# Placement of the per-block sum of TensorE and VectorE tap products in the conformer depthwise convolution

A Trainium2 kernel in raw Bass, reviewed for correctness before it was run.

## The reference

~~~python
import math
import jax, jax.numpy as jnp
from jax import lax
import numpy as np
D_MODEL = 1024
BATCH = 1
SEQ = 512
DEPTH = 4
CHUNK = 64
N_META = 16
N_MIXERS = 3
N_POOL_LAYERS = (DEPTH + 2) // 3
N_DIFF_LAYERS = (DEPTH + 1) // 3
N_CONV_LAYERS = DEPTH // 3
POOL_WINDOWS = (2, 4, 8, 16)
POOL_GROUP = D_MODEL // len(POOL_WINDOWS)
DA_HEADS = 8
DA_HEAD_DIM = D_MODEL // (2 * DA_HEADS)
Q_BLOCK = 128
REL_BUCKETS = 32
REL_MAX_DIST = 128
CONV_WIDTH = 31
FFN_HIDDEN = ((8 * D_MODEL + 3 * 256 - 1) // (3 * 256)) * 256
RMS_EPS = 1e-6
LN_EPS = 1e-5
SUBLN_EPS = 1e-5
kernel_name = 'hybrid_pool_diffattn_conformer_trunk'
def rmsnorm(x, g, eps=RMS_EPS):
    xf = x.astype(jnp.float32)
    y = xf * lax.rsqrt(jnp.mean(xf * xf, axis=-1, keepdims=True) + eps)
    return (y * g.astype(jnp.float32)).astype(x.dtype)
def layernorm(x, g, b, eps=LN_EPS):
    xf = x.astype(jnp.float32)
    mu = jnp.mean(xf, axis=-1, keepdims=True)
    var = jnp.mean(jnp.square(xf - mu), axis=-1, keepdims=True)
    y = (xf - mu) * lax.rsqrt(var + eps)
    return (y * g.astype(jnp.float32) + b.astype(jnp.float32)).astype(x.dtype)
def chunk_id(pos):
    return jnp.where(pos < N_META, 0, 1 + (pos - N_META) // CHUNK)
def t5_bucket(rel):
    half = REL_BUCKETS // 2
    max_exact = half // 2
    offset = jnp.where(rel > 0, half, 0)
    n = jnp.abs(rel)
    log_ratio = jnp.log(jnp.maximum(n, 1).astype(jnp.float32) / max_exact) / math.log(REL_MAX_DIST / max_exact)
    large = jnp.minimum(max_exact + (log_ratio * (half - max_exact)).astype(jnp.int32), half - 1)
    return offset + jnp.where(n < max_exact, n, large)
def trailing_mean(xg, win):
    L = xg.shape[1]
    cs0 = jnp.pad(jnp.cumsum(xg.astype(jnp.float32), axis=1), ((0, 0), (1, 0), (0, 0)))
    lagged = jnp.pad(cs0, ((0, 0), (win, 0), (0, 0)))[:, 1:L + 1]
    count = jnp.minimum(jnp.arange(1, L + 1), win).astype(jnp.float32)[None, :, None]
    return (cs0[:, 1:] - lagged) / count
def pool_mixer(h, w, b, scale):
    B_, L, _ = h.shape
    groups = []
    for g, win in enumerate(POOL_WINDOWS):
        hg = h[..., g * POOL_GROUP:(g + 1) * POOL_GROUP]
        groups.append(trailing_mean(hg, win).astype(h.dtype) - hg)
    pooled = jnp.stack(groups, axis=2)
    mixed = jnp.einsum('blgc,gcd->blgd', pooled, w).reshape(B_, L, D_MODEL)
    return (mixed + b) * scale
def diff_attention(h, w_qkv, w_o, lq1, lk1, lq2, lk2, subln_g, rel_bias_table, lam_init):
    B_, L, _ = h.shape
    q, k, v = jnp.split(h @ w_qkv, 3, axis=-1)
    Lp = -(-L // Q_BLOCK) * Q_BLOCK
    pad = ((0, 0), (0, Lp - L), (0, 0))
    q = jnp.pad(q, pad).reshape(B_, Lp, DA_HEADS, 2, DA_HEAD_DIM)
    k = jnp.pad(k, pad).reshape(B_, Lp, DA_HEADS, 2, DA_HEAD_DIM)
    v = jnp.pad(v, pad).reshape(B_, Lp, DA_HEADS, 2 * DA_HEAD_DIM)
    f32 = jnp.float32
    lam = (jnp.exp(jnp.sum(lq1.astype(f32) * lk1.astype(f32)))
           - jnp.exp(jnp.sum(lq2.astype(f32) * lk2.astype(f32))) + lam_init)
    key_pos = jnp.arange(Lp, dtype=jnp.int32)
    key_chunk = chunk_id(key_pos)
    n_blk = Lp // Q_BLOCK
    qb = q.reshape(B_, n_blk, Q_BLOCK, DA_HEADS, 2, DA_HEAD_DIM).transpose(1, 0, 2, 3, 4, 5)
    scale = DA_HEAD_DIM ** -0.5
    def one_block(args):
        qi, blk = args
        q_pos = blk * Q_BLOCK + jnp.arange(Q_BLOCK, dtype=jnp.int32)
        s = jnp.einsum('bqhcd,bkhcd->bhcqk', qi, k).astype(f32) * scale
        bias = rel_bias_table.astype(f32)[t5_bucket(key_pos[None, :] - q_pos[:, None])]
        s = s + bias.transpose(2, 0, 1)[None, :, None]
        mask = key_chunk[None, :] <= chunk_id(q_pos)[:, None]
        p = jax.nn.softmax(jnp.where(mask, s, -jnp.inf), axis=-1)
        wts = p[:, :, 0] - lam * p[:, :, 1]
        return jnp.einsum('bhqk,bkhe->bqhe', wts.astype(v.dtype), v)
    o = lax.map(one_block, (qb, jnp.arange(n_blk, dtype=jnp.int32)))
    o = o.transpose(1, 0, 2, 3, 4).reshape(B_, Lp, DA_HEADS, 2 * DA_HEAD_DIM)[:, :L]
    o = rmsnorm(o, subln_g, SUBLN_EPS) * (1.0 - lam_init)
    return o.reshape(B_, L, D_MODEL) @ w_o
def conformer_conv(h, w_in, b_in, dw_w, dw_b, ln_g, ln_b, w_out, b_out):
    a, gate = jnp.split(h @ w_in + b_in, 2, axis=-1)
    u = a * jax.nn.sigmoid(gate)
    u = jnp.pad(u, ((0, 0), (CONV_WIDTH - 1, 0), (0, 0)))
    u = lax.conv_general_dilated(u, dw_w[:, None, :], window_strides=(1,), padding='VALID',
                                 dimension_numbers=('NWC', 'WIO', 'NWC'),
                                 feature_group_count=D_MODEL) + dw_b
    u = jax.nn.silu(layernorm(u, ln_g, ln_b))
    return u @ w_out + b_out
def swiglu_ffn(h, w_gate, w_up, w_down):
    return (jax.nn.silu(h @ w_gate) * (h @ w_up)) @ w_down
def _normal(k, shape, scale):
    return jax.random.normal(k, shape, jnp.float32) * scale
def setup_inputs(seed: int = 0) -> dict:
    key = jax.random.key(seed)
    ks = jax.random.split(key, 32)
    D, F = D_MODEL, FFN_HIDDEN
    return {
        'x': _normal(ks[0], (BATCH, SEQ, D), 1.0),
        'meta_tokens': _normal(ks[1], (N_META, D), 1.0),
        'norm_mix_g': 1.0 + _normal(ks[2], (DEPTH, D), 0.05),
        'norm_ffn_g': 1.0 + _normal(ks[3], (DEPTH, D), 0.05),
        'final_norm_g': 1.0 + _normal(ks[4], (D,), 0.05),
        'rel_bias_table': _normal(ks[5], (REL_BUCKETS, DA_HEADS), 0.5),
        'pool_w': _normal(ks[6], (N_POOL_LAYERS, len(POOL_WINDOWS), POOL_GROUP, POOL_GROUP), POOL_GROUP ** -0.5),
        'pool_b': _normal(ks[7], (N_POOL_LAYERS, D), 0.02),
        'pool_scale': 0.5 + _normal(ks[8], (N_POOL_LAYERS, D), 0.05),
        'attn_w_qkv': _normal(ks[9], (N_DIFF_LAYERS, D, 3 * D), D ** -0.5),
        'attn_w_o': _normal(ks[10], (N_DIFF_LAYERS, D, D), D ** -0.5),
        'attn_lambda_q1': _normal(ks[11], (N_DIFF_LAYERS, DA_HEAD_DIM), 0.1),
        'attn_lambda_k1': _normal(ks[12], (N_DIFF_LAYERS, DA_HEAD_DIM), 0.1),
        'attn_lambda_q2': _normal(ks[13], (N_DIFF_LAYERS, DA_HEAD_DIM), 0.1),
        'attn_lambda_k2': _normal(ks[14], (N_DIFF_LAYERS, DA_HEAD_DIM), 0.1),
        'attn_subln_g': 1.0 + _normal(ks[15], (N_DIFF_LAYERS, 2 * DA_HEAD_DIM), 0.05),
        'conv_w_in': _normal(ks[16], (N_CONV_LAYERS, D, 2 * D), D ** -0.5),
        'conv_b_in': _normal(ks[17], (N_CONV_LAYERS, 2 * D), 0.02),
        'conv_dw_w': _normal(ks[18], (N_CONV_LAYERS, CONV_WIDTH, D), CONV_WIDTH ** -0.5),
        'conv_dw_b': _normal(ks[19], (N_CONV_LAYERS, D), 0.02),
        'conv_ln_g': 1.0 + _normal(ks[20], (N_CONV_LAYERS, D), 0.05),
        'conv_ln_b': _normal(ks[21], (N_CONV_LAYERS, D), 0.02),
        'conv_w_out': _normal(ks[22], (N_CONV_LAYERS, D, D), D ** -0.5),
        'conv_b_out': _normal(ks[23], (N_CONV_LAYERS, D), 0.02),
        'ffn_w_gate': _normal(ks[24], (DEPTH, D, F), D ** -0.5),
        'ffn_w_up': _normal(ks[25], (DEPTH, D, F), D ** -0.5),
        'ffn_w_down': _normal(ks[26], (DEPTH, F, D), F ** -0.5),
    }
def reference(x, meta_tokens, norm_mix_g, norm_ffn_g, final_norm_g, rel_bias_table,
              pool_w, pool_b, pool_scale,
              attn_w_qkv, attn_w_o, attn_lambda_q1, attn_lambda_k1, attn_lambda_q2, attn_lambda_k2, attn_subln_g,
              conv_w_in, conv_b_in, conv_dw_w, conv_dw_b, conv_ln_g, conv_ln_b, conv_w_out, conv_b_out,
              ffn_w_gate, ffn_w_up, ffn_w_down):
    B_ = x.shape[0]
    meta = jnp.broadcast_to(meta_tokens[None].astype(x.dtype), (B_, N_META, D_MODEL))
    h = jnp.concatenate([meta, x], axis=1)
    for i in range(DEPTH):
        mixer, j = i % N_MIXERS, i // N_MIXERS
        y = rmsnorm(h, norm_mix_g[i])
        if mixer == 0:
            y = pool_mixer(y, pool_w[j], pool_b[j], pool_scale[j])
        elif mixer == 1:
            lam_init = 0.8 - 0.6 * math.exp(-0.3 * i)
            y = diff_attention(y, attn_w_qkv[j], attn_w_o[j], attn_lambda_q1[j], attn_lambda_k1[j],
                               attn_lambda_q2[j], attn_lambda_k2[j], attn_subln_g[j], rel_bias_table, lam_init)
        else:
            y = conformer_conv(y, conv_w_in[j], conv_b_in[j], conv_dw_w[j], conv_dw_b[j],
                               conv_ln_g[j], conv_ln_b[j], conv_w_out[j], conv_b_out[j])
        h = h + y
        h = h + swiglu_ffn(rmsnorm(h, norm_ffn_g[i]), ffn_w_gate[i], ffn_w_up[i], ffn_w_down[i])
    return rmsnorm(h[:, N_META:], final_norm_g)
_drawn_inputs = setup_inputs
def setup_inputs(seed=0):
    import zlib
    import numpy as np
    out = dict(_drawn_inputs(seed))
    spreads = {}
    factors = {'conv_b_in': 6.062, 'conv_dw_b': 3.624, 'conv_ln_b': 6.416, 'conv_b_out': 4.35}
    for name, (base, spread) in spreads.items():
        noise = np.random.default_rng([zlib.crc32(name.encode()), seed]).standard_normal(out[name].shape)
        drawn = base * np.exp(spread * noise) if base else spread * noise
        out[name] = __import__('jax').numpy.asarray(drawn.astype(out[name].dtype))
    for name, factor in factors.items():
        out[name] = (out[name] * factor).astype(out[name].dtype)
    return out
~~~

## The kernel before

This version passed the check below.

Parts that the change does not touch are left out, as marked.

~~~python
import math
from contextlib import ExitStack
import numpy as np
import concourse.bass as bass
from concourse import mybir
F32 = mybir.dt.float32
F32R = mybir.dt.float32r
I32 = mybir.dt.int32
ALU = mybir.AluOpType
ACT = mybir.ActivationFunctionType
ds = bass.ds
P = 128
D = 1024
SEQ = 512
META = 16
TOK = META + SEQ
HALF = TOK // 2
NB = D // P
NF = 2816 // P
HEADS = 8
HEAD_DIM = 64
BUCKETS = 32
MAX_DIST = 128
CHUNK = 64
TAPS = 31
TENSOR_TAPS = 13
UPAD = TAPS - 1
WINDOWS = (2, 4, 8, 16)
PADW = META + TOK
QT = SEQ // P
RMS_EPS, LN_EPS, SUBLN_EPS = 1e-6, 1e-5, 1e-5
LAM_INIT = 0.8 - 0.6 * math.exp(-0.3 * 1)
SLOT = 1024
SLOTS = 4
DOWN_SPLIT = (6, 6, 5, 5)
MASKED = -1e30
LOWEST = -3e38
RSQRT_SEED = 0x5F3759DF
REL0 = -(TOK - 1)
REL_N = P - REL0
REL_PITCH = 656
# ... lines 42 to 44 left out
ROWS = 64
(R_POOL0, R_FFN0, R_ATTN, R_FFN1, R_CONV, R_LN, R_FFN2, R_POOL3, R_FFN3, R_FINAL) = range(10)
SUMS_BY_TENSOR = (R_POOL0, R_LN)
(H_IN, H_POOL0, H_FFN0, H_ATTN, H_FFN1, H_CONV, H_FFN2, H_POOL3, H_FFN3) = range(9)
def t5_bucket(rel):
    half, exact = BUCKETS // 2, BUCKETS // 4
    n = abs(rel)
    if n >= exact:
        ratio = np.log(np.float32(n) / np.float32(exact)) / np.float32(math.log(MAX_DIST / exact))
        n = min(exact + int(np.float32(ratio * np.float32(half - exact))), half - 1)
    return n + (half if rel > 0 else 0)
def bucket_runs():
    runs = []
    for i in range(REL_N):
        b = t5_bucket(REL0 + i)
        if runs and runs[-1][2] == b:
            runs[-1][1] += 1
        else:
# ... lines 63 to 82 left out
class Placer:
    def __init__(self, nc, offset, end):
        self.nc, self.offset, self.end = nc, offset, end
    def __call__(self, name, shape, dt=F32):
        tensor = self.nc.alloc_sbuf_tensor_at(name, shape, dt, offset=self.offset)
        self.offset += -(-4 * int(np.prod(shape[1:])) // 32) * 32
        assert self.offset <= self.end, (name, self.offset - self.end)
        return tensor
class Memory:
    def __init__(self, nc, ctx):
# ... lines 93 to 95 left out
        ctx.enter_context(nc.sbuf_tensor("arena", [P, words], F32))
# ... lines 97 to 267 left out
def wait(eng, sem, value):
    if not (isinstance(value, int) and value <= 0):
        eng.wait_ge(sem, value)
def pool_sums(r):
    return sum(x not in SUMS_BY_TENSOR for x in range(r))
def turn_number(h, what):
    if isinstance(h, int) and h == 1:
        return {"v": 0, "w0": 1, "w1": 2, "w2": 3}[what]
    if isinstance(h, int) and h == HEADS + 1:
        return 6 * h - 8 + {"w3": 0, "o": 1}[what]
    return h * 6 + ({"w3": 0, "v": 1, "o": 2, "w0": 3, "w1": 4, "w2": 5}[what] - 8)
def wt_at(j):
    return P * (j * (j + 1) // 2)
def trunk(nc, a, out):
# ... lines 282 to 284 left out
    with ctx:
        m = Memory(nc, ctx)
        s = Semaphores(lambda name: ctx.enter_context(nc.semaphore(name)))
        raw_in = [ctx.enter_context(nc.semaphore(f"raw_in{i}")) for i in range(SLOTS)]
        ps = ctx.enter_context(nc.psum_tensor("ps", [P, 8, 512], F32))
        rel_dram = nc.dram_tensor("rel_scratch", [HEADS, P, REL_PITCH], F32, kind="Internal").ap()
# ... lines 291 to 439 left out
        def _(pe):
            def chunk(bank, half, slot, col, x_hi, x_lo, begin, end):
                for w, xs in ((m.w_hi, (x_hi, x_lo)), (m.w_lo, (x_hi,))):
                    for n, x in enumerate(xs):
                        for hf in range(2):
                            mm = pe.matmul(ps[:, bank + hf, 0:half], w[:, slot, col:col + P], x(hf),
                                           start=begin and w is m.w_hi and n == 0, stop=end and w is m.w_lo)
                return mm
            def operand(t, k, t0, half):
# ... lines 449 to 468 left out
            def pool_layer(name, r, hn):
# ... lines 470 to 475 left out
                for g in range(4):
# ... lines 477 to 489 left out
                    mm.then_inc(s.tile_used, 1)
            def convolve(c, par):
                pe.wait_ge(s.taps_ready, c + 1)
                pe.wait_ge(s.u_lo_ready, c + 1)
                for tap in range(TENSOR_TAPS):
                    for n, (w, u) in enumerate(((m.tap_hi, m.u_hi), (m.tap_hi, m.u_lo), (m.tap_lo, m.u_hi))):
                        for hf in range(2):
                            mm = pe.matmul(ps[:, 4 * par + 2 + hf, 0:HALF], w[:, par, tap, :],
                                           u[:, par, tap + hf * HALF:tap + (hf + 1) * HALF],
                                           start=tap == 0 and n == 0, stop=tap == TENSOR_TAPS - 1 and n == 2)
                mm.then_inc(s.conv_done, 1)
            def pair_layer(name, n, e0, r, yn, hn, t0, half, conv=False):
                tile0 = first[name]
                def pairs(i, head):
                    for par in range(2):
                        base = 4 * par
                        if head:
                            pe.wait_ge(s.h_ready, NB * hn + 7 + par)
                        else:
                            pe.wait_ge(s.pairs_read, i * 2 + (e0 + par - 1))
                        for c in range(2):
                            t = tile0 + 2 * par + c
                            if conv and c == 1 and not head:
                                pe.wait_ge(s.cv_ready, i * 2 + (par - 1))
                            if head and par == 1 and c == 1:
                                pe.wait_ge(s.rstd_ready, r + 1)
                            pe.wait_ge(s.lo_ready, i * 4 + (t + 1))
                            for k in range(NB):
                                if head and par == 0 and c == 0:
                                    pe.wait_ge(s.y_ready, NB * yn + k + 1)
                                mm = chunk(base + 2 * c, half, t % SLOTS, k * P, operand(m.y_hi, k, t0, half),
                                           operand(m.y_lo, k, t0, half), k == 0, k == NB - 1)
                            mm.then_inc(s.tile_used, 1)
                            if head and par == 0:
                                if c == 0:
                                    pe.wait_ge(s.h_ready, NB * (hn + 1))
                                    sum_tokens(r)
                                else:
                                    spread_rstd(r)
                        if conv and not (head and par == 0):
                            convolve(i * 2 + (par - 1), 1 - par)
                pairs(0, True)
                with pe.Fori(1, n // 2) as i:
# ... lines 533 to 535 left out
            def out_layer(name, hn, x_hi, x_lo, split, per_round, ready, ready0, entry, t0=0, half=HALF):
                tile0 = first[name]
                per = per_round * len(split)
                def round_of(i, head):
                    for g in range(per_round):
                        base = 4 * (g % 2)
                        if head and g < 2:
                            pe.wait_ge(*entry[g])
                        else:
                            pe.wait_ge(s.h_ready, i * per_round + (NB * hn + g - 1))
                        k = 0
                        for c, n in enumerate(split):
                            t = tile0 + g * len(split) + c
                            pe.wait_ge(s.lo_ready, i * per + (t + 1))
                            for kk in range(n):
                                if head and g == 0:
                                    pe.wait_ge(ready, ready0 + k + 1)
                                mm = chunk(base, half, t % SLOTS, kk * P, operand(x_hi, k, t0, half),
# ... lines 554 to 564 left out
            def project(h, c, k0, k1):
                head = isinstance(h, int) and h == 0
                tile0 = first["attn"]
                if k0 == 0:
                    if head and c == 0:
                        pe.wait_ge(s.h_ready, NB * H_FFN0 + 7)
                    elif c == 2:
                        pe.wait_ge(s.qkv_read, h * 3 + 1)
                    elif not head:
                        pe.wait_ge(s.qkv_read, h * 3)
                for k in range(k0, k1):
                    t = tile0 + (c if c < 2 else 2 + k // 4)
                    kk = k if c < 2 else k % 4
                    if kk == 0:
                        pe.wait_ge(s.lo_ready, h * 4 + (t + 1))
                    if head and c == 0:
                        pe.wait_ge(s.y_ready, NB * 1 + k + 1)
                    mm = chunk((0, 2, 0)[c], HALF, t % SLOTS, kk * P, operand(m.y_hi, k, 0, HALF),
# ... lines 583 to 603 left out
            def weights_times_v(h):
                for j in range(QT + 1):
# ... lines 606 to 611 left out
                    for n, (hi, lo, vi, rows) in enumerate(parts):
                        for x, (w, v) in enumerate(((hi, m.v_hi), (lo, m.v_hi), (hi, m.v_lo))):
                            mm = pe.matmul(o, w, v[0:rows, vi, :], start=n == 0 and x == 0,
                                           stop=n == len(parts) - 1 and x == 2)
                mm.then_inc(s.pv_done, 1)
            def turn_rows(rows, meta):
# ... lines 618 to 622 left out
            def attention_step(h, proj, mid, old):
# ... lines 624 to 643 left out
                if proj:
                    project(h, 0, 6, 8)
                    if isinstance(h, int) and h == 0:
                        pe.wait_ge(s.h_ready, NB * (H_FFN0 + 1))
                        sum_tokens(R_ATTN)
# ... lines 649 to 670 left out
                if proj:
                    project(h, 1, 6, 8)
                    if isinstance(h, int) and h == 0:
                        spread_rstd(R_ATTN)
                if mid:
# ... lines 676 to 755 left out
        def _(act):
# ... lines 757 to 775 left out
            def rounds(name, groups, per_group, n_rounds, epilogue, peel=False):
# ... lines 777 to 783 left out
                if peel:
                    one(0, False)
                with act.Fori(int(peel), n_rounds - 1) as i:
                    one(i, False)
                one(n_rounds - 1, True)
# ... lines 789 to 889 left out
            def conv_gate(c):
                act.wait_ge(s.pairs_read, c + (2 * NF + 1))
                act.activation(m.cv_sig[:, :], m.cv_gate[:, :], ACT.Sigmoid, bias=vec_col(ROW_CONV_IN + 1, c))\
                   .then_inc(s.sig_ready, 1)
                par = conv_parity[0] % 2
                conv_parity[0] += 1
                act.wait_ge(s.u_ready, c + 1)
                wait(act, s.conv_done, c - 1)
                act.activation(m.u_hi[:, par, :], m.cv_u[:, :], ACT.Copy).then_inc(s.u_hi_ready, 1)
                for tap in range(TENSOR_TAPS):
                    for dst, w in ((m.tap_hi, m.vec_hi), (m.tap_lo, m.vec_lo)):
                        e = act.activation(dst[:, par, tap, :], m.ident[:, :], ACT.Copy,
                                           scale=w[:, ds(c * ROWS + (ROW_DW + tap), 1)].bitcast(F32))
                e.then_inc(s.taps_ready, 1)
# ... lines 904 to 920 left out
        def _(dve):
# ... lines 922 to 947 left out
            def rstd_of(r, eps, n=5, spread=True):
# ... lines 949 to 955 left out
                e = dve.tensor_scalar(m.tok_x[:, 0:n], sums, 1.0 / D, eps, ALU.mult, ALU.add)
                if not spread:
                    e.then_inc(s.rstd_ready, 1)
                rsqrt(m.tok_x[:, 0:n], m.tok_r[:, 0:n], n)
                if not spread:
                    return
                for i in range(QT):
# ... lines 963 to 969 left out
            def rounds(name, groups, per_group, n_rounds, epilogue, before=None):
                tiles_of = ahead(name, groups, per_group, n_rounds)
                per_round = groups // n_rounds
                def one(i, last, head=False):
                    for g in range(per_round):
                        for t, n in tiles_of(last, g):
                            split_lo(t, i, per_round * per_group, n)
                        if head and g == 0 and before:
                            before()
                        epilogue(i * per_round + g)
# ... lines 980 to 1039 left out
            def out_rounds(name, per_group, n_rounds, half, t0, bank_bias, yn, row):
                def add(d):
# ... lines 1042 to 1051 left out
                    e.then_inc(s.h_ready, 1)
                    if row is not None:
                        y_lo(d, yn, row, 0, TOK)
                parity = [0]
# ... lines 1056 to 1069 left out
                    dve.wait_ge(s.silu_ready, f + (f0 + 1))
                    dve.tensor_tensor(m.hid[:, 0:n], m.silu[:, 0:n], m.up[:, 0:n], ALU.mult).then_inc(s.hid_ready, 1)
                    dve.wait_ge(s.hid_hi_ready, f + (f0 + 1))
                    dve.tensor_tensor(blk(m.hid_lo, f, t0, n), m.hid[:, 0:n], blk(m.hid_hi, f, t0, n).bitcast(F32),
                                      ALU.subtract).then_inc(s.hidden_ready, 1)
                rounds(f"up{layer}", NF, 2, NF // 2, pair, lambda: rstd_of(r, RMS_EPS))
                out_rounds(f"down{layer}", 4, NB // 2, half, t0, None, yn, row)
            def row_maxima(h, j):
                rows = P if j < QT else META
                keys = META + (j + 1) * P if j < QT else META
                col = BIAS0 - META - j * P if j < QT else BIAS0
                dve.drain()
                dve.wait_ge(s.scores_done, h * 5 + (j + 1))
                if j == 0:
                    dve.wait_ge(s.bias_cur_ready, h + 1)
                dve.memset(m.tok_t[:, 7:8], 0.0)
                top = m.row_max
                for c in range(2):
                    n = min(keys, 512)
                    dve.tensor_tensor_reduce(out=m.scores[0:rows, c, 0:n], in0=ps[0:rows, 4 + c, 0:n],
                                             in1=m.bias_cur[0:rows, col:col + n], scale=1.0, scalar=LOWEST,
                                             op0=ALU.add, op1=ALU.max, accum_out=m.row_max[0:rows, c:c + 1])
                dve.drain()
                if keys > 512:
                    top = m.row_max1
                    for c in range(2):
                        dve.tensor_tensor_reduce(out=m.scores[:, c, 512:keys], in0=ps[:, 6 + c, 0:keys - 512],
                                                 in1=m.bias_cur[:, col + 512:col + keys], scale=1.0,
                                                 scalar=m.row_max[:, c:c + 1], op0=ALU.add, op1=ALU.max,
                                                 accum_out=m.row_max1[:, c:c + 1])
                    dve.drain()
                dve.tensor_scalar(m.neg_max[0:rows, :], top[0:rows, :], -1.0, None, ALU.mult)\
                   .then_inc(s.scores_read, 1)
            def combine(h, j):
                rows = P if j < QT else META
                keys = META + (j + 1) * P if j < QT else META
                w = (m.weights0, m.weights1)[j % 2] if j < QT else m.weights_meta
                dve.wait_ge(s.exps_ready, h * 5 + (j + 1))
                dve.reciprocal(m.row_rcp[0:rows, :], m.row_sum[0:rows, :])
                dve.drain()
                dve.tensor_scalar(m.row_scale[0:rows, 0:1], m.row_rcp[0:rows, 1:2], m.neg_lam[0:rows, 0:1], None,
                                  ALU.mult)
                dve.tensor_scalar(m.scores[0:rows, 0, 0:keys], m.scores[0:rows, 0, 0:keys], m.row_rcp[0:rows, 0:1],
                                  None, ALU.mult)
                dve.drain()
                dve.scalar_tensor_tensor(out=w[0:rows, 0:keys], in0=m.scores[0:rows, 1, 0:keys],
                                         scalar=m.row_scale[0:rows, 0:1], in1=m.scores[0:rows, 0, 0:keys],
                                         op0=ALU.mult, op1=ALU.add).then_inc(s.weights_ready, 1)
            def weights_lo(h, what, j):
                dve.wait_ge(s.turned_hi, turn_number(h, what) + 1)
                at = slice(wt_at(j), wt_at(j + 1))
                dve.tensor_tensor(m.wt_lo[:, at], ps[:, 7, 0:(j + 1) * P], m.wt_hi[:, at].bitcast(F32), ALU.subtract)
                e = dve.tensor_tensor(m.wtm_lo[:, j, :], ps[0:META, 6, 0:P], m.wtm_hi[:, j, :].bitcast(F32),
                                      ALU.subtract)
                if j == 3:
                    e = dve.tensor_tensor(m.wtm_lo[:, QT, :], ps[0:META, 6, P:2 * P],
                                          m.wtm_hi[:, QT, :].bitcast(F32), ALU.subtract)
                e.then_inc(s.turned_lo, 1)
            def read_projection(h, c, x, scale):
                dve.wait_ge(s.tile_used, h * 4 + (first["attn"] + (1, 2, 4)[c]))
                dve.scalar_tensor_tensor(out=halves(x[:, :]), in0=banks((0, 2, 0)[c], HALF), scalar=scale,
                                         in1=halves(m.rstd[:, :]), op0=ALU.mult, op1=ALU.mult)\
                   .then_inc(s.qkv_read, 1)
            def attention_step(h, proj, mid, old):
                h1, h2 = h - 1, h - 2
                t0 = first["attn"]
                if mid:
                    for c, (lo, hi, x) in enumerate(((m.q_lo, m.q_hi, m.q), (m.k_lo, m.k_hi, m.k))):
                        dve.wait_ge(s.qk_hi_ready, h1 * 2 + (c + 1))
                        dve.tensor_tensor(lo[:, :], x[:, :], hi[:, :].bitcast(F32), ALU.subtract)\
                           .then_inc(s.qk_ready, 1)
                if old:
                    weights_lo(h, "w3", 3)
                if mid:
                    row_maxima(h1, 0)
                if proj:
                    split_lo(t0 + 2, h, 4, 512)
                if mid:
                    combine(h1, 0)
                if proj:
                    if isinstance(h, int) and h == 0:
                        rstd_of(R_ATTN, RMS_EPS)
                    dve.drain()
                    read_projection(h, 0, m.q, HEAD_DIM ** -0.5)
                if old:
                    dve.wait_ge(s.o_squares, h2 + 1)
                    dve.tensor_scalar(m.tok_x[:, 0:5], m.o_ss[:, 0:5], 1.0 / P, SUBLN_EPS, ALU.mult, ALU.add)
                    rsqrt(m.tok_x[:, 0:5], m.tok_r[:, 0:5], 5)
                    dve.tensor_tensor(m.o_rows[:, :, :], m.o_rows[:, :, :],
                                      m.tok_r[:, 0:5].rearrange("p (j o) -> p j o", o=1).to_broadcast([P, 5, P]),
                                      ALU.mult).then_inc(s.o_scaled, 1)
                if mid:
                    dve.wait_ge(s.turned_hi, turn_number(h, "v") + 1)
                    dve.tensor_tensor(m.v_lo[:, 1:, :], ps[:, 7, :].rearrange("p (j e) -> p j e", j=QT),
                                      m.v_hi[:, 1:, :].bitcast(F32), ALU.subtract)
                    dve.tensor_tensor(m.v_lo[0:META, 0, :], ps[0:META, 6, 0:P], m.v_hi[0:META, 0, :].bitcast(F32),
                                      ALU.subtract).then_inc(s.turned_lo, 1)
                    row_maxima(h1, 1)
                if proj:
                    split_lo(t0 + 3, h, 4, 512)
                if mid:
                    combine(h1, 1)
                if old:
                    dve.wait_ge(s.turned_hi, turn_number(h, "o") + 1)
                    dve.scalar_tensor_tensor(out=blk(m.o_lo, h2, META, SEQ), in0=ps[:, 7, :],
                                             scalar=m.sub_gain[:, 0:1], in1=blk(m.o_hi, h2, META, SEQ).bitcast(F32),
                                             op0=ALU.mult, op1=ALU.subtract)
                    dve.scalar_tensor_tensor(out=blk(m.o_lo, h2, 0, META), in0=ps[:, 6, 0:META],
                                             scalar=m.sub_gain[:, 0:1], in1=blk(m.o_hi, h2, 0, META).bitcast(F32),
                                             op0=ALU.mult, op1=ALU.subtract).then_inc(s.turned_lo, 1)
                if mid:
                    row_maxima(h1, 2)
                if proj:
                    split_lo(t0 + 4, h, 4, SLOT)
                if mid:
                    weights_lo(h, "w0", 0)
                    combine(h1, 2)
                if proj:
                    read_projection(h, 1, m.k, 1.0)
                if mid:
                    row_maxima(h1, 3)
                if proj:
                    split_lo(t0 + 5, h, 4, SLOT)
                if mid:
                    weights_lo(h, "w1", 1)
                    combine(h1, 3)
                    row_maxima(h1, 4)
                    combine(h1, 4)
                    weights_lo(h, "w2", 2)
                if proj:
                    read_projection(h, 2, m.v, 1.0)
            for t in range(2):
                split_lo(t, 0, 0, cols[t])
            dve.wait_ge(s.rows_turned, 1)
            dve.tensor_copy(m.h[:, :].rearrange("p (d n) -> p d n", d=NB)[:, :, 0:META],
                            ps[:, 6, 0:NB * META].rearrange("p (d n) -> p d n", d=NB))
            for d in range(NB):
                dve.wait_ge(s.rows_turned, d + 2)
                dve.tensor_copy(blk(m.h, d, META, SEQ), ps[:, d % 6, :]).then_inc(s.h_ready, 1)
            dve.wait_ge(s.rows_turned, NB + 2)
            dve.tensor_copy(m.vec[:, :], ps[:, 7, :]).then_inc(s.vec_ready, 1)
            dve.wait_ge(s.lam_in, 16 * 4)
            for n in range(2):
                dve.drain()
                e = dve.tensor_tensor_reduce(out=m.lam_prod[:, :], in0=m.lam_rows[:, 2 * n, :],
                                             in1=m.lam_rows[:, 2 * n + 1, :], scale=1.0, scalar=0.0, op0=ALU.mult,
                                             op1=ALU.add, accum_out=m.lam_s[:, n:n + 1])
            e.then_inc(s.lam_sums, 1)
            dve.tensor_scalar(m.sub_gain[:, :], vec_col(ROW_SUBLN, 0), 1.0 - LAM_INIT, None, ALU.mult)
            dve.wait_ge(s.lam_exps, 1)
            dve.scalar_tensor_tensor(out=m.neg_lam[:, :], in0=m.lam_s[:, 3:4], scalar=-LAM_INIT,
                                     in1=m.lam_s[:, 2:3], op0=ALU.add, op1=ALU.subtract)
            pool_layer("pool0", 0, R_POOL0, ROW_MIX + 0, H_POOL0, 0, ROW_FFN + 0, 0, TOK)
            ffn(0, R_FFN0, 1, ROW_MIX + 1)
            attention_step(0, True, False, False)
            attention_step(1, True, True, False)
            with dve.Fori(2, HEADS) as h:
                attention_step(h, True, True, True)
            attention_step(HEADS, False, True, True)
            attention_step(HEADS + 1, False, False, True)
            out_rounds("attn_out", 1, 2, HALF, 0, None, 2, ROW_FFN + 1)
            ffn(1, R_FFN1, 3, ROW_MIX + 2)
            conv_parity = [0]
            dve.wait_ge(s.vec_hi_ready, 1)
            dve.tensor_tensor(m.vec_lo[:, :], m.vec[:, :], m.vec_hi[:, :].bitcast(F32), ALU.subtract)\
               .then_inc(s.vec_lo_ready, 1)
            def add_products(c, par):
                dve.wait_ge(s.conv_done, c + 1)
                dve.tensor_tensor(halves(blk(m.cv, c)), banks(4 * par + 2, HALF), halves(blk(m.cv, c)), ALU.add)\
                   .then_inc(s.cv_ready, 1)
            def conv_block(c):
                par = conv_parity[0] % 2
                base = 4 * par
                conv_parity[0] += 1
                r2 = halves(m.rstd[:, :])
                dve.wait_ge(s.tile_used, c * 2 + (first["conv_in"] + 2))
                dve.tensor_tensor(halves(m.cv_gate[:, :]), banks(base + 2, HALF), r2, ALU.mult)\
                   .then_inc(s.pairs_read, 1)
                dve.tensor_tensor(halves(m.cv_a[:, :]), banks(base, HALF), r2, ALU.mult)
                dve.drain()
                dve.wait_ge(s.sig_ready, c + 1)
                dve.scalar_tensor_tensor(out=m.cv_u[:, UPAD:], in0=m.cv_a[:, :], scalar=vec_col(ROW_CONV_IN, c),
                                         in1=m.cv_sig[:, :], op0=ALU.add, op1=ALU.mult).then_inc(s.u_ready, 1)
                dve.drain()
                sums = (blk(m.cv, c), m.cv_odd[:, :])
                for n, tap in enumerate(range(TENSOR_TAPS, TAPS)):
                    u = m.cv_u[:, tap:tap + TOK]
                    if n == 0:
                        dve.tensor_scalar(sums[0], u, vec_col(ROW_DW + tap, c), vec_col(ROW_DWB, c), ALU.mult, ALU.add)
                    elif n == 1:
                        dve.tensor_scalar(sums[1], u, vec_col(ROW_DW + tap, c), None, ALU.mult)
                    else:
                        if n % 2 == 0:
                            dve.drain()
                        dve.scalar_tensor_tensor(out=sums[n % 2], in0=u, scalar=vec_col(ROW_DW + tap, c),
                                                 in1=sums[n % 2], op0=ALU.mult, op1=ALU.add)
                    if n == 3:
                        dve.wait_ge(s.u_hi_ready, c + 1)
                        dve.tensor_tensor(m.u_lo[:, par, :], m.cv_u[:, :], m.u_hi[:, par, :].bitcast(F32),
                                          ALU.subtract).then_inc(s.u_lo_ready, 1)
                dve.drain()
                dve.tensor_tensor(sums[0], sums[0], sums[1], ALU.add)
                dve.drain()
                if not (isinstance(c, int) and c == 0):
                    add_products(c - 1, 1 - par)
            def conv_start():
                dve.memset(m.cv_u[:, 0:UPAD], 0.0)
                rstd_of(R_CONV, RMS_EPS)
            rounds("conv_in", NB, 2, NB // 2, conv_block, conv_start)
            add_products(NB - 1, 1)
            dve.wait_ge(s.cv_sums, 1)
            dve.tensor_scalar(halves(m.cv_mean[:, :]), banks(4, HALF), 1.0 / D, None, ALU.mult)
            dve.drain()
            for c in range(NB):
                dve.tensor_tensor(blk(m.cv, c), blk(m.cv, c), m.cv_mean[:, :], ALU.subtract)\
                   .then_inc(s.cv_centred, 1)
            rstd_of(R_LN, LN_EPS)
            for c in range(NB):
                dve.tensor_tensor(blk(m.cv, c), blk(m.cv, c), m.rstd[:, :], ALU.mult).then_inc(s.cv_scaled, 1)
            for c in range(NB):
                dve.wait_ge(s.cv_hi_ready, c + 1)
                dve.tensor_tensor(blk(m.cv_lo, c), blk(m.cv, c), blk(m.cv_hi, c).bitcast(F32), ALU.subtract)\
                   .then_inc(s.cv_lo_ready, 1)
            out_rounds("conv_out", 1, 2, HALF, 0, ROW_CONV_OUT, 4, ROW_FFN + 2)
            ffn(2, R_FFN2, None, None)
            dve.wait_ge(s.pool_ready, 1)
            pool_layer("pool3", 1, R_POOL3, ROW_MIX + 3, H_POOL3, 5, ROW_FFN + 3, 0, TOK)
            ffn(3, R_FFN3, None, None, META, SEQ // 2)
            rstd_of(R_FINAL, RMS_EPS, QT, False)
            dve.wait_ge(s.gain_in, 16)
            for i in range(QT):
                dve.wait_ge(s.out_turned, i + 1)
                dve.scalar_tensor_tensor(out=m.out_rows[:, i, :].rearrange("p (b n) -> p b n", b=2),
                                         in0=ps[:, 2 * i:2 * i + 2, :], scalar=m.tok_r[:, i:i + 1],
                                         in1=m.gain_rows[:, :].rearrange("p (b n) -> p b n", b=2),
                                         op0=ALU.mult, op1=ALU.mult).then_inc(s.out_ready, 1)
INPUTS = """x meta_tokens norm_mix_g norm_ffn_g final_norm_g rel_bias_table pool_w pool_b pool_scale
    attn_w_qkv attn_w_o attn_lambda_q1 attn_lambda_k1 attn_lambda_q2 attn_lambda_k2 attn_subln_g
    conv_w_in conv_b_in conv_dw_w conv_dw_b conv_ln_g conv_ln_b conv_w_out conv_b_out
    ffn_w_gate ffn_w_up ffn_w_down""".split()
def kernel(**inputs):
    import concourse.bacc as bacc
    from concourse.bass_utils import run_bass_kernel_spmd
    nc = bacc.Bacc("TRN2", target_bir_lowering=False, num_devices=1)
    arrays, a = {}, {}
    for name in INPUTS:
        arrays[f"in_{name}"] = np.ascontiguousarray(inputs[name])
        a[name] = nc.dram_tensor(f"in_{name}", arrays[f"in_{name}"].shape, F32, kind="ExternalInput").ap()
    out = nc.dram_tensor("out_rows_dram", (1, SEQ, D), F32, kind="ExternalOutput").ap()
    trunk(nc, a, out)
    r = run_bass_kernel_spmd(nc, [arrays], core_ids=[0])
    return r.results[0]["out_rows_dram"]
~~~

## The change

VectorE finishes each depthwise-convolution block by adding TensorE's 13-tap partial sum, held in PSUM, to its own 18-tap sum in `m.cv`. The change makes that addition for block `c - 1` partway through the tap loop of block `c`, rather than after it. The PSUM banks are then freed and `cv_ready` is raised sooner, so TensorE waits less before the next gate product. The addition also sits between two drains that the loop already has, which lets the separate drain at the end of each block go.

~~~diff
--- before.py
+++ after.py
@@ -1266,13 +1266,12 @@
                     if n == 3:
                         dve.wait_ge(s.u_hi_ready, c + 1)
                         dve.tensor_tensor(m.u_lo[:, par, :], m.cv_u[:, :], m.u_hi[:, par, :].bitcast(F32),
                                           ALU.subtract).then_inc(s.u_lo_ready, 1)
+                    if n == 9 and not (isinstance(c, int) and c == 0):
+                        add_products(c - 1, 1 - par)
                 dve.drain()
                 dve.tensor_tensor(sums[0], sums[0], sums[1], ALU.add)
-                dve.drain()
-                if not (isinstance(c, int) and c == 0):
-                    add_products(c - 1, 1 - par)
             def conv_start():
                 dve.memset(m.cv_u[:, 0:UPAD], 0.0)
                 rstd_of(R_CONV, RMS_EPS)
             rounds("conv_in", NB, 2, NB // 2, conv_block, conv_start)
~~~

## The check

The check is the build for the chip, then a run in the instruction-level simulator with its race detector on. The run must end, and the outputs must be finite and agree with the reference within bounds. The ways it can end:

A. it passes
B. a data race: two accesses to the same memory (SBUF, PSUM or DRAM) that nothing orders, a PSUM bank conflict among them
C. a semaphore race: a wait that different increments can meet, or an increment or clear that is not ordered with a wait and can change what the wait sees
D. deadlock or hang: instructions wait on each other for ever, whether the build finds the cycle, the simulator stops, or the run times out
E. NaN or inf turns up in an output or on the way
F. wrong values: finite, but they differ from the reference by more than the check allows
G. a read of memory that was never written or still holds another tile's data, or an access out of bounds
H. the build refuses the kernel: no space, an operand or instruction that the hardware rules do not allow, or a check of the builder such as low-precision accumulation
I. the chip stops the program with an error

## The review, before the run

**Tap loop.** `TAPS - TENSOR_TAPS` is 18, so `n` runs 0..17 and the new call is reached once per block, at `n == 9` (tap 22). At that point `sums[1]` has just been written. `add_products(c - 1, 1 - par)` touches `blk(m.cv, c - 1)`, which is neither accumulator of block `c`. The drain at `n == 10` follows. Safe.

**`blk(m.cv, c - 1)` for c = 1..7.** Its last writer is the closing `tensor_tensor(sums[0], sums[0], sums[1], ALU.add)` of block `c - 1`, which no longer has a drain behind it. Block `c` drains after `cv_a`, after `cv_u`, and at n = 2, 4, 6 and 8 before the read at n = 9. Ordered.

**`m.cv_odd`.** The closing add reads it and the next block rewrites it at n = 1, after two drains. Safe.

**Deadlock.** In block `c`, `add_products(c - 1)` waits for `conv_done >= c`. TensorE runs `convolve(c - 1)` right after pair `c`, and VectorE has already waited for that pair through `tile_used`. `convolve(c - 1)` needs `taps_ready >= c` and `u_lo_ready >= c`, both raised from block `c - 1`'s work. ScalarE's `conv_gate(c - 1)` needs `u_ready >= c` and `conv_done >= c - 2`. Nothing waits on a later part of block `c`. No cycle.

**PSUM banks.** `convolve(c - 1, 1 - par)` fills banks `4*(1-par)+2` and the one after. Pair `c + 1` rewrites them only after `cv_ready >= c`, and that increment is still attached to the read in `add_products(c - 1)`. `convolve(c - 1)` itself overwrites the gate banks after `u_lo_ready >= c`, which follows the gate read and a drain. No collision.

**Counts.** Blocks 1..7 give seven `cv_ready` increments, and the tail call `add_products(NB - 1, 1)` gives the eighth. `conv_parity` advances by two per round, so the parity inside `Fori` stays right.

**The tail deserves the least trust.** After `rounds("conv_in", ...)` the code calls `add_products(NB - 1, 1)`. It reads and rewrites `blk(m.cv, 7)`. The last VectorE instruction of block 7 is now the closing add, which writes the same `blk(m.cv, 7)`.

In the old code the sequence was closing add, drain, `add_products(6, 0)`, `add_products(7, 1)`. That drain also protected the tail call. In the new code it is closing add, `wait_ge(s.conv_done, 8)`, then a `tensor_tensor` that reads the closing add's output.

The wait does not replace the drain. `conv_done` reaches 8 when `convolve(7)` ends. That starts from `taps_ready >= 8` and `u_lo_ready >= 8`. VectorE raises `u_lo_ready` at n == 3 of block 7, fourteen taps before the closing add. `taps_ready` descends from `u_ready`, which is earlier still. TensorE can therefore signal without the closing add having completed.

The Trainium skill's VectorE page says that a same-engine read after write is not made safe by program order, and reports stale tails measured with no semaphore between the two instructions. The kernel agrees: it drains between dependent tap accumulations even with another instruction between them, and it drained here before. A race detector that holds same-engine accesses to this rule will report a write-to-read (and write-to-write) conflict on `blk(m.cv, 7)`.

The end of `rounds` is not shown. A drain there would close the gap, but the per-block drain made one unnecessary.

**Numerics, shapes, initialisation.** The additions, their operands and their order within each `cv` block are unchanged. No new buffer or operand form appears. If the simulator executes in order the values would be correct, so the detector would speak first.

Chances: A 11%, B 84%, C 1%, D 1%, E 0.5%, F 1.5%, G 0.5%, H 0.3%, I 0.2%.

Forecast: B.

## The result

The version failed with a data race.

~~~text
RaceCondition: Single-core race (core 0)
READ(cv_123) without proper synchronization with prior op WRITE(cv_123) which is DVE instruction #1480, but this READ is only synchronized with DVE instructions through #1479.
Prior Instruction I-11841 : DVE TensorTensor out=[dt.float32@cv_123_set+3696:[[4224, 128], [1, 528]]] in=[dt.float32@cv_123_set+3696:[[4224, 128], [1, 528]], dt.float32@cv_odd_122_set:[[528, 128], [1, 528]]] op=AluOpType.add 
Current Instruction I-11843 : DVE TensorTensor wait:S[conv_done]>=8 out=[dt.float32@cv_123_set+3696:[[4224, 128], [1, 528]]] in=[dt.float32@ps_set+3072:[[4096, 128], [512, 2], [1, 264]], dt.float32@cv_123_set+3696:[[4224, 128], [1, 528]]] op=AluOpType.add  update:S[cv_ready]++1
~~~

## The repair

A later version passed the same check. Against the failing version:

~~~diff
--- before.py
+++ after.py
@@ -1269,18 +1269,19 @@
                                           ALU.subtract).then_inc(s.u_lo_ready, 1)
                     if n == 9 and not (isinstance(c, int) and c == 0):
                         add_products(c - 1, 1 - par)
                 dve.drain()
                 dve.tensor_tensor(sums[0], sums[0], sums[1], ALU.add)
             def conv_start():
                 dve.memset(m.cv_u[:, 0:UPAD], 0.0)
                 rstd_of(R_CONV, RMS_EPS)
             rounds("conv_in", NB, 2, NB // 2, conv_block, conv_start)
+            dve.drain()
             add_products(NB - 1, 1)
             dve.wait_ge(s.cv_sums, 1)
             dve.tensor_scalar(halves(m.cv_mean[:, :]), banks(4, HALF), 1.0 / D, None, ALU.mult)
             dve.drain()
             for c in range(NB):
                 dve.tensor_tensor(blk(m.cv, c), blk(m.cv, c), m.cv_mean[:, :], ALU.subtract)\
                    .then_inc(s.cv_centred, 1)
             rstd_of(R_LN, LN_EPS)
             for c in range(NB):
~~~

## Why

The fault is the pairing of two lines that now follow each other on VectorE. The closing add of a conv block is `dve.tensor_tensor(sums[0], sums[0], sums[1], ALU.add)`, where `sums[0]` is `blk(m.cv, c)`. The call after the loop is `add_products(NB - 1, 1)`, which reads and rewrites `blk(m.cv, 7)`. The change deleted the `dve.drain()` that stood after the closing add, and moved the in-block `add_products(c - 1, 1 - par)` up to `n == 9`.

For blocks 0 to 6 the deletion is harmless. The closing add of block `c - 1` is read at `n == 9` of block `c`. By then VectorE has drained after `cv_a`, after `cv_u`, and at n = 2, 4, 6 and 8. Block 7 has no successor, so no later block supplies a drain. Its partial sum is finished by the tail call.

The tool's message matches this place. Both instructions name `cv_123_set+3696`, and a block is 528 columns wide, so 3696 = 7 × 528 is block 7. The prior instruction is the add with `cv_odd_122_set`, the closing add. The current one takes `ps_set+3072`, which is 6 × 512, bank 6. That is `banks(4 * 1 + 2, HALF)`, the tail call with `par` = 1. The closing add is DVE instruction #1480, and the reader is ordered only through #1479, one short.

The wait on the reader, `wait:S[conv_done]>=8`, does not close the gap. The eighth `conv_done` comes from `convolve(7)`. That call needs `taps_ready >= 8` and `u_lo_ready >= 8`. VectorE raises `u_lo_ready` at `n == 3` of block 7, before the taps at n = 4 to 17 and before the closing add. `taps_ready` follows from ScalarE work that waits on `u_ready`, which is earlier again. Neither increment carries the completion of the closing add, so TensorE's signal carries no knowledge of it back.

In the version before, the order was closing add, drain, `add_products(6, 0)`, `add_products(7, 1)`. The drain at the end of each block stood ahead of two readers: the in-block call and, after the last block, the tail call. The in-block call reads block `c - 1`, which the earlier drains of block `c` already cover, so it did not depend on that drain. The tail call did, and the change put nothing in its place there.

The repair adds one `dve.drain()` between `rounds("conv_in", NB, 2, NB // 2, conv_block, conv_start)` and `add_products(NB - 1, 1)`. It makes VectorE wait until block 7's closing add is complete before the tail call issues. This is a real ordering, not a silencing: the conflicting accesses remain and are now sequenced. It is the only line in the repair diff. The early call at `n == 9` and the missing per-block drain stay as they were, and that version passed, so neither is a fault in itself.

Putting the drain back at the end of every block would also order the pair, at the cost of a drain per block (not run). The report does not settle whether the simulator's values would have been wrong, because the race report came first.

## On a chip

The Trainium skill's VectorE page says program order alone does not make a same-engine read after write safe, and reports a stale tail measured on trn2, so the pair is a genuine hazard there. Whether this pair would go wrong is not shown: both instructions walk the same 528 columns in the same order, and the reader also waits on `conv_done`, whose timing against the closing add was not measured.

## The review in hindsight

The review was right on both the letter and the place. The deciding step was to follow the deleted drain past the loop: "That drain also protected the tail call." It then tested the wait in the printed code that might have replaced the drain, the `conv_done` wait. It traced that wait back to `u_lo_ready` at `n == 3`, before the closing add.

It predicted a conflict on `blk(m.cv, 7)`, and the report names exactly that block. It rightly cleared the moved call itself, which the passing repair confirms. It left one thing open, whether the unprinted end of `rounds` contains a drain. The report shows that nothing there ordered the pair.

## What to carry to other kernels

When a drain is removed from a loop body because later trips contain others, list every reader it protected, including code after the last trip, where no later trip supplies a drain. A semaphore wait on the reader orders the earlier write only if some link of the signalling chain is itself ordered after that write's completion, so trace the chain back link by link. On VectorE, program order alone does not make it safe for an instruction to read what an earlier one wrote, so check for an explicit drain or a semaphore between them.
